# A change to a kernel

A Trainium2 kernel in Tile. Each change is traced through the code before it is run; then its result is given, and at the end why.

## The inputs

From the reference program:

~~~python
D_MODEL = 1024
BATCH = 1
SEQ = 512
DEPTH = 2
CHUNK = 64
N_A_LAYERS = DEPTH // 2
N_B_LAYERS = DEPTH - N_A_LAYERS
MLA_HEADS = 8
Q_LORA = 384
KV_LORA = 256
NOPE_DIM = 128
ROPE_DIM = 64
V_DIM = 128
ROPE_THETA = 10000.0
Q_BLOCK = 128
B_HEADS = 16
B_HEAD_DIM = 64
LEFT_CHUNKS = 8
BAND = (LEFT_CHUNKS + 1) * CHUNK
MAX_REL = 256
REL_TABLE = MAX_REL + CHUNK
D_FF = -(-8 * D_MODEL // (3 * 256)) * 256
EPS = 1e-6
DEPTH_2 = 1
N_HEADS = 8
HEAD_DIM = 64
N_KV_GROUPS = 2
HEADS_PER_GROUP = N_HEADS // N_KV_GROUPS
ATTN_WIDTH = N_HEADS * HEAD_DIM
KV_WIDTH = N_KV_GROUPS * HEAD_DIM
CMP_BLOCK = 32
CMP_STRIDE = 16
CMP_HIDDEN = 128
SEL_BLOCK = 64
SEL_TOP = 16
WINDOW = 512
Q_CHUNK = 64
FORCE_BONUS = 1.0e4
NEG_INF = -1.0e30
CONV_CH = 512
CONV_WIDTH = 31
FFN_DIM = 2816
FFN_CONV_WIDTH = 3
NORM_EPS = 1e-6
IN_SIZES = (ATTN_WIDTH, KV_WIDTH, KV_WIDTH, KV_WIDTH, KV_WIDTH, KV_WIDTH, KV_WIDTH,
            3 * N_HEADS, 2 * CONV_CH, 2 * D_MODEL)
N_IN = sum(IN_SIZES)
def setup_inputs(seed=0):
    out = dict(first_inputs(seed))
    for name, value in second_inputs(seed + 1).items():
        if name != "x":
            out[name + "_2"] = value
    return out
def setup_inputs(seed=0):
    import zlib
    import numpy as np
    out = dict(_drawn_inputs(seed))
    spreads = {}
    factors = {'norm1_g_2': 4.783,
     'cmp_pe_k_2': 8.0,
     'cmp_pe_v_2': 7.585,
     'cmp_k_w1_2': 5.377,
     'cmp_k_w2_2': 5.47,
     'conv_dw_b_2': 8.0,
     'conv_ln_g_2': 5.845,
     'conv_ln_b_2': 22.098,
     'norm2_g_2': 2.827,
     'ffn_dw_b_2': 7.447}
    for name, (base, spread) in spreads.items():
        noise = np.random.default_rng([zlib.crc32(name.encode()), seed]).standard_normal(out[name].shape)
        drawn = base * np.exp(spread * noise) if base else spread * noise
        out[name] = __import__('jax').numpy.asarray(drawn.astype(out[name].dtype))
    for name, factor in factors.items():
        out[name] = (out[name] * factor).astype(out[name].dtype)
    return out
~~~

## The kernel

This version passes the check below. Parts that the changes do not touch are left out, as marked.

~~~python
import math
from contextlib import ExitStack, contextmanager
import concourse.bass as bass
import concourse.tile as tile
from concourse import mybir
from concourse.masks import make_identity
F32 = mybir.dt.float32
F32R = mybir.dt.float32r
I32 = mybir.dt.int32
AF = mybir.ActivationFunctionType
ALU = mybir.AluOpType
AX = mybir.AxisListType
PSUM = bass.MemoryType.PSUM
PE, ACT, DVE, POOL = (getattr(mybir.EngineType, e) for e in ("PE", "Activation", "DVE", "Pool"))
BOUND = PE, ACT, DVE, POOL
P = 128
S = 512
D = 1024
NT = S // P
NK = D // P
FF = 2816
NF = FF // P
EPS = 1e-6
NEG = -1.0e30
MLA_H, Q_LORA, KV_LORA, NOPE, ROPE, VD = 8, 384, 256, 128, 64, 128
B_H, HD = 16, 64
N_H, G, J = 8, 2, 4
NCMP = 32
CONV_CH, CONV_W = 512, 31
PAD = CONV_W - 1
STEPS_MLA = dict(step="PFPTFTFTPFPT", lag=2)
STEPS_CHUNKED = dict(step="PFPTFTPFTFPT", lag=3)
STEPS_NSA = dict(step="FFPTFPTFPTPT", lag=4, tlag=1)
BANKS = {"a": 3, "s": 2, "t": 2, "o": 1}
ACC0, ACC1, FFN_PS = "ssto", "aaat", "aa"
TURNS = (0.25, 0.7)
class Net:
    def __init__(self, ctx, tc, A, out):
        self.tc, self.nc, self.A, self.out = tc, tc.nc, A, out
        pool = lambda name, **k: ctx.enter_context(tc.tile_pool(name=name, **k))
        self.const = pool("const", bufs=1)
        self.wp = pool("wp", bufs=1)
        self.xp = pool("xp", bufs=1)
        self.scrp = pool("scrp", bufs=1)
        self.smallp = pool("smallp", bufs=8)
        self.psp = pool("psp", bufs=1, space=PSUM)
        self.n = 0
        nc = self.nc
        self.ident = self.const.tile([P, P], F32, name="ident")
        make_identity(nc, self.ident)
        self.nhalf = self.const.tile([P, 1], F32, name="nhalf")
        nc.gpsimd.memset(self.nhalf, -0.5)
        self.X = [self.xp.tile([P, D], F32, name=f"X{t}") for t in range(NT)]
        self.xH = self.xL = None
# ... lines 55 to 57 left out
    def order(self, *engines):
        traced = self.nc.cur_bb.bb.instructions
        n = len(traced)
        yield
        for i in traced[n:]:
            if i.engine in engines:
                if i.engine in self.prev:
                    self.tc.add_manual_dep(
                        i, self.prev[i.engine].name,
                        mybir.DependencyInfo(mybir.DependencyClass.NoSync, mybir.DependencyReason.DATA),
                        reason="order")
                self.prev[i.engine] = i
    def weave(self, main, fill):
        total, done, i = sum(c for c, _ in fill), 0.0, 0
        with self.order(PE):
            for n, f in enumerate(main):
                f()
                while i < len(fill) and done + fill[i][0] / 2 <= total * (n + 1) / len(main):
                    done += fill[i][0]
                    fill[i][1]()
                    i += 1
            for c, f in fill[i:]:
                f()
    def nm(self, s):
        self.n += 1
        return f"{s}_{self.n}"
    def ps(self, tag):
        bufs = BANKS[tag]
        return self.psp.tile([P, 512], F32, tag=tag, bufs=bufs, name=self.nm("ps" + tag))
    def scr(self, cols=512, dtype=F32):
        return self.scrp.tile([P, 512], dtype, tag="scr", bufs=6, name=self.nm("scr"))[:, :cols]
    def small(self, cols=1):
        return self.smallp.tile([P, 4], F32, tag="sm", bufs=24, name=self.nm("sm"))[:, :cols]
    def gain(self, src, cols=D):
        t = self.scrp.tile([P, D], F32, tag="gain", bufs=2, name=self.nm("gain"))
        self.nc.sync.dma_start(t[:, :cols], src.to_broadcast([P, cols]))
        return t
    def split(self, H, L, src, scale=None):
        if scale is not None:
            self.nc.scalar.activation(H, src, AF.Copy, scale=scale)
            self.nc.vector.scalar_tensor_tensor(L, src, scale, H.bitcast(F32), op0=ALU.mult, op1=ALU.subtract)
            return
        self.nc.scalar.copy(H, src)
        self.nc.vector.tensor_sub(L, src, H.bitcast(F32))
    def wload(self, *a):
        return self.fetch(*a)()
    def fetch(self, src, shape, gains=None):
# ... lines 105 to 107 left out
        raw = self.wp.tile([P, 1024], F32, tag="raw", bufs=2, name=self.nm("raw"))
        H = self.wp.tile([P, 1024], F32R, tag="wH", bufs=5, name=self.nm("wH"))
        L = self.wp.tile([P, 1024], F32R, tag="wL", bufs=5, name=self.nm("wL"))
# ... lines 111 to 113 left out
        def parts():
            if gains is None:
                self.split(H[:, :n], L[:, :n], raw[:, :n])
            else:
                for i in range(a):
                    g = gains[:, i:i + 1]
                    nc.scalar.activation(H3[:, i], raw3[:, i], AF.Copy, scale=g)
                    nc.vector.scalar_tensor_tensor(
                        L3[:, i], raw3[:, i], g, H3[:, i].bitcast(F32), op0=ALU.mult, op1=ALU.subtract)
            return H3, L3
        return parts
    def mm3(self, ps, sH, sL, mH, mL, first, last):
        nc = self.nc
        nc.tensor.matmul(ps, sH, mH, start=first, stop=False)
        nc.tensor.matmul(ps, sH, mL, start=False, stop=False)
        nc.tensor.matmul(ps, sL, mH, start=False, stop=last)
# ... lines 130 to 142 left out
    def projT(self, items, nk, xH, xL, segs=((0, S),)):
        for lo, hi in segs:
            for ps, wH, wL in items:
                for k in range(nk):
                    self.mm3(ps[:, lo:hi], wH(k), wL(k), xH(k)[:, lo:hi], xL(k)[:, lo:hi], k == 0, k == nk - 1)
    def rstd(self, ms, more=0.0):
        r = self.small()
        self.nc.gpsimd.tensor_scalar(r, ms, more, EPS, op0=ALU.add, op1=ALU.add)
        self.nc.gpsimd.tensor_tensor(r, r, self.nhalf, op=ALU.pow)
        return r
    def load_x(self, t):
        for h in range(2):
            c = slice(h * 512, (h + 1) * 512)
            self.nc.sync.dma_start(self.X[t][:, c], self.A["x"][t * P:(t + 1) * P, c])
    def new_xT(self):
        self.xH = self.xp.tile([P, NK, S], F32R, tag="xH", name=self.nm("xH"))
        self.xL = self.xp.tile([P, NK, S], F32R, tag="xL", name=self.nm("xL"))
    def xh(self, k):
        return self.xH[:, k]
    def xl(self, k):
        return self.xL[:, k]
    def prenorm(self, t, g):
# ... lines 165 to 167 left out
        def norm():
# ... lines 169 to 173 left out
            for h in range(2):
                xn.append(self.scr())
                xs = self.X[t][:, h * 512:(h + 1) * 512]
                if g is None:
                    if h:
                        nc.scalar.activation(xn[h], xs, AF.Copy, scale=r)
                    else:
                        nc.vector.tensor_scalar(xn[h], xs, r, None, op0=ALU.mult)
                else:
                    nc.vector.scalar_tensor_tensor(xn[h], xs, r, g[:, h * 512:(h + 1) * 512], op0=ALU.mult, op1=ALU.mult)
        def turn():
            for h in range(2):
                ps = self.ps("s")
                for k in range(4):
                    nc.tensor.transpose(ps[:, k * P:(k + 1) * P], xn[h][:, k * P:(k + 1) * P], self.ident)
                ps4 = ps.rearrange("p (k c) -> p k c", k=4)
                self.split(self.xH[:, 4 * h:4 * h + 4, tok], self.xL[:, 4 * h:4 * h + 4, tok], ps4)
        return norm, turn
    class Down:
        def __init__(self, net, nk, sH, sL, src):
            self.net, self.nk, self.sH, self.sL, self.src = net, nk, sH, sL, src
            self.acc, self.w, self.begun = [[None] * NT, [None] * NT], {}, {}
        def load(self, h, c):
            if (h, c) not in self.w:
                self.w[h, c] = self.net.wload(self.src(h, c), (2, 512))
        def block(self, h, c, t):
            done = self.begun.get((h, c, t), 0)
            tok = slice(t * P, (t + 1) * P)
            H, L = self.w[h, c]
            for n in range(done, 6):
                i, n = divmod(n, 3)
                k = 2 * c + i
                s, w = (self.sH, self.sH, self.sL)[n](k)[:, tok], (H, L, H)[n][:, i]
                yield lambda s=s, w=w, k=k, n=n: self.net.nc.tensor.matmul(
                    self.acc[h][t], s, w, start=k + n == 0, stop=k == self.nk - 1 and n == 2)
        def all(self, h, c, t):
            for f in self.block(h, c, t):
                f()
        def early(self, chunks, tiles):
            out = []
            for c in chunks:
                self.load(0, c)
                for t in tiles:
                    if self.acc[0][t] is None:
                        self.acc[0][t] = self.net.ps("a")
                    out += [(2.0, f) for f in self.block(0, c, t)]
                    self.begun[0, c, t] = 6
            return out
# ... lines 222 to 250 left out
    def down_norm(self, d, post_g, then):
# ... lines 252 to 255 left out
        def sq(t, ps, i):
            nc.scalar.activation(self.scr(), ps, AF.Square, scale=1.0 / 32, accum_out=ms[t][:, i:i + 1])
        def half(t, ps, h=0):
            sq(t, ps, h)
            nc.vector.tensor_mul(ps, ps, post_g[:, h * 512:(h + 1) * 512])
        def done(t, p0, p1):
            half(t, p1, 1)
            r = self.rstd(ms[t][:, 0:1], ms[t][:, 1:2])
            for h, ps in enumerate((p0, p1)):
                x = self.X[t][:, h * 512:(h + 1) * 512]
                nc.vector.scalar_tensor_tensor(x, ps, r, x, op0=ALU.mult, op1=ALU.add)
            return then(t)
        self.down(d, half, done)
    def down_add(self, d, then):
        nc = self.nc
        then = then()
        def half(t, ps, h=0):
            c = slice(h * 512, (h + 1) * 512)
            nc.vector.tensor_add(self.X[t][:, c], self.X[t][:, c], ps)
        def done(t, p0, p1):
            half(t, p1, 1)
            return then(t)
        self.down(d, half, done)
    def ffn(self, wa, wb, wd, fin, conv=None):
        nc = self.nc
        with self.tc.tile_pool(name=self.nm("ffn"), bufs=1) as fp:
            fH = fp.tile([P, NF, S], F32R, name=self.nm("fH"))
            fL = fp.tile([P, NF, S], F32R, name=self.nm("fL"))
            def finish(f, pa, pb):
                if conv is None:
                    s = self.scr()
                    nc.scalar.activation(s, pa, AF.Silu)
                    o = self.scr()
                    nc.vector.tensor_mul(o, s, pb)
                else:
                    us = []
                    for ps, c in ((pa, f), (pb, NF + f)):
                        u = self.scr()
                        nc.scalar.activation(u, ps, AF.Identity, scale=conv[:, c, 2:3], bias=conv[:, c, 3:4])
                        for d in (1, 2):
                            nc.vector.scalar_tensor_tensor(
                                u[:, d:], ps[:, :S - d], conv[:, c, 2 - d:3 - d], u[:, d:], op0=ALU.mult, op1=ALU.add)
                        us.append(u)
                    nc.scalar.activation(us[0], us[0], AF.Silu)
                    o = us[0]
                    nc.vector.tensor_mul(o, us[0], us[1])
                self.split(fH[:, f], fL[:, f], o)
            f = 0
            while f < NF:
                n = 2 if f == 0 else 1
                items = []
                for g in range(f, f + n):
                    for w in (wa, wb):
                        H, L = self.wload(w(g), (NK, P))
                        items.append((self.ps(ACC1[len(items)] if n > 1 else FFN_PS[len(items)]),
                                      lambda k, H=H: H[:, k], lambda k, L=L: L[:, k]))
                if f == 0:
                    self.first_group(items)
                else:
                    self.projT(items, NK, self.xh, self.xl)
                for g in range(n):
                    finish(f + g, items[2 * g][0], items[2 * g + 1][0])
                f += n
            fin(self.Down(self, NF, lambda k: fH[:, k], lambda k: fL[:, k], wd))
    def attend(self, ap, scores, bias, gate, pv, first, last):
        nc = self.nc
        st = {}
        def front(i):
            if i == 0:
                st["r"] = [self.small(NT) for _ in range(3)]
                st["s"], st["b"] = [], bias()
            mn, sm, rc = st["r"]
            n = (i + 1) * P
            c = slice(i, i + 1)
            ps = self.ps("s")[:, :n]
            scores(i, ps)
            si = ap.tile([P, n], F32, tag=f"s{i}", bufs=2, name=self.nm("s"))
            nc.vector.tensor_tensor_reduce(si, ps, st["b"][:, S - n:], op0=ALU.add, op1=ALU.min, scale=1.0,
                                           scalar=-NEG, accum_out=mn[:, c])
            nc.scalar.activation(si, si, AF.Exp, scale=-1.0, bias=mn[:, c], accum_out=sm[:, c])
            nc.vector.reciprocal(rc[:, c], sm[:, c])
            if gate is None:
                nc.vector.tensor_scalar(si, si, rc[:, c], None, op0=ALU.mult)
            elif i == NT - 1:
                nc.vector.tensor_mul(rc[:, c], rc[:, c], gate(i))
                nc.scalar.activation(si, si, AF.Copy, scale=rc[:, c])
            else:
                nc.vector.tensor_scalar(si, si, rc[:, c], gate(i), op0=ALU.mult, op1=ALU.mult)
            st["s"].append(si)
        def turn(j):
            n = S - j * P
            pt = self.ps("t")[:, :n]
            for i in range(j, NT):
                nc.tensor.transpose(pt[:, (i - j) * P:(i - j + 1) * P], st["s"][i][:, j * P:(j + 1) * P], self.ident)
            pH = ap.tile([P, n], F32R, tag=f"pH{j}", name=self.nm("pH"))
            pL = ap.tile([P, n], F32R, tag=f"pL{j}", name=self.nm("pL"))
            self.split(pH, pL, pt)
            st[j] = pH, pL
        def back(j):
            pv(j, *st.pop(j), j * P, first and j == 0, last and j == NT - 1)
        call = lambda f, i: (lambda: f(i))
        return [[call(f, i) for i in range(NT)] for f in (front, turn, back)]
    def attention(self, units, fill, step, lag, tlag=0, extra=lambda h: []):
        n = len(units)
        todo = {x: iter([f for u in units for f in u[i]]) for i, x in enumerate("FTP")}
        todo["T"] = iter([None] * tlag + [f for u in units for f in u[1]])
        todo["P"] = iter([None] * lag + [f for u in units for f in u[2]])
        for h in range(-1, n):
            order = "FFFF" if h < 0 else step if h < n - 1 else "TPTPTPTPTPTPPPPPPP"
            pieces = [next(todo[x], None) for x in order]
            self.weave(extra(h) + [f for f in pieces if f], fill(h))
    def stack_q(self, ap, ps, half, scale=1.0, bufs=4):
        nc = self.nc
        q = ap.tile([P, S], F32R, tag="qs", bufs=bufs, name=self.nm("qs"))
        r = slice(64 * half, 64 * half + 64)
        o = slice(64 - 64 * half, 128 - 64 * half)
        nc.scalar.activation(q[r], ps[r], AF.Copy, scale=scale)
        nc.vector.scalar_tensor_tensor(q[o], ps[r], scale, q[r].bitcast(F32), op0=ALU.mult, op1=ALU.subtract)
        return q
    def stack_k(self, ap, ps, half, bufs, dma=True):
        nc = self.nc
        kA = ap.tile([P, S], F32R, tag="kA", bufs=bufs, name=self.nm("kA"))
        kB = ap.tile([P, S], F32R, tag="kB", bufs=bufs, name=self.nm("kB"))
        r = slice(64 * half, 64 * half + 64)
        o = slice(64 - 64 * half, 128 - 64 * half)
        nc.scalar.copy(kA[r], ps[r])
        nc.vector.tensor_sub(kB[r], ps[r], kA[r].bitcast(F32))
        if dma:
            nc.gpsimd.dma_start(kA[o], kA[r])
            nc.gpsimd.dma_start(kB[o], kB[r])
        else:
            nc.scalar.copy(kA[o], ps[r])
            nc.vector.tensor_sub(kB[o], ps[r], kA[r].bitcast(F32))
        return kA, kB
    def scores64(self, q, kA, kB):
        nc = self.nc
        def f(i, ps):
            n = (i + 1) * P
            qi = q[:, i * P:(i + 1) * P]
            nc.tensor.matmul(ps, qi, kA[:, :n], start=True, stop=False)
            nc.tensor.matmul(ps, qi, kB[:, :n], start=False, stop=True)
        return f
    def pv64(self, po, v):
        nc = self.nc
        def f(j, pH, pL, lo, first, last):
            nc.tensor.matmul(po[:, lo:], v(j), pH, start=first, stop=False)
            nc.tensor.matmul(po[:, lo:], v(j), pL, start=False, stop=last)
        return f
    def merge64(self, po, o, half):
        nc = self.nc
        r = slice(64 * half, 64 * half + 64)
        x = slice(64 - 64 * half, 128 - 64 * half)
        nc.scalar.copy(o[r], po[x])
        return nc.vector.tensor_add(o[r], o[r], po[r])
    def rope_tables(self, ap):
        nc, A = self.nc, self.A
        n = NT * 32
        pos_i = ap.tile([P, NT], I32, name="pos_i")
        nc.sync.dma_start(pos_i, A["positions"])
        pos = ap.tile([P, NT], F32, name="pos")
        nc.vector.tensor_copy(pos, pos_i)
        inv = ap.tile([P, 32], F32, name="inv")
        nc.sync.dma_start(inv, A["inv_freq"].to_broadcast([P, 32]))
        ang = self.scr(n)
        for t in range(NT):
            nc.vector.tensor_scalar(ang[:, t * 32:(t + 1) * 32], inv, pos[:, t:t + 1], None, op0=ALU.mult)
        MAGIC = 12582912.0
        INV2PI = 1.0 / (2.0 * math.pi)
        C = (6.28125, 0.0019340515136718750, 2.0 * math.pi - 6.28125 - 0.0019340515136718750)
        res = []
        for name, quarter in (("cos", 0.25), ("sin", 0.0)):
            k = self.scr(n)
            r = ap.tile([P, n], F32, name="r" + name)
            nc.vector.tensor_scalar(k, ang, INV2PI, quarter, op0=ALU.mult, op1=ALU.add)
            nc.vector.tensor_scalar(k, k, MAGIC, None, op0=ALU.add)
            nc.vector.tensor_scalar(k, k, MAGIC, None, op0=ALU.subtract)
            nc.vector.scalar_tensor_tensor(r, k, -C[0], ang, op0=ALU.mult, op1=ALU.add)
            for c in C[1:]:
                nc.vector.scalar_tensor_tensor(r, k, -c, r, op0=ALU.mult, op1=ALU.add)
            if quarter:
                nc.vector.tensor_scalar(r, r, math.pi / 2, None, op0=ALU.add)
# ... lines 437 to 440 left out
    def rope(self, dst, src, cos, sin, h):
        nc = self.nc
        bc = lambda a: a.unsqueeze(1).to_broadcast([P, h, 32])
        t1, t2 = src[:, :, 0:32], src[:, :, 32:64]
        m = self.scr(2 * h * 32).rearrange("p (s h f) -> p s h f", s=2, h=h)
        nc.vector.tensor_mul(dst[:, :, 0:32], t1, bc(cos))
        nc.vector.tensor_mul(dst[:, :, 32:64], t2, bc(cos))
        nc.vector.tensor_mul(m[:, 0], t2, bc(sin))
        nc.vector.tensor_mul(m[:, 1], t1, bc(sin))
        nc.vector.tensor_sub(dst[:, :, 0:32], dst[:, :, 0:32], m[:, 0])
        nc.vector.tensor_add(dst[:, :, 32:64], dst[:, :, 32:64], m[:, 1])
    def mla(self, post_g, then):
        nc, A = self.nc, self.A
        scale = -(NOPE + ROPE) ** -0.5
        with self.tc.tile_pool(name="mla", bufs=1) as ap:
            cH = ap.tile([P, 6, S], F32R, name="cH")
            cL = ap.tile([P, 6, S], F32R, name="cL")
            def low_rank(t, w, m, n, tag):
                p = self.ps(tag)
                tok = slice(t * P, (t + 1) * P)
                for k in range(NK):
                    H, L = w[k // m]
                    self.mm3(p[:, :n], self.xh(k)[:, tok], self.xl(k)[:, tok], H[:, k % m], L[:, k % m],
                             k == 0, k == NK - 1)
                return p
            def normed(out, p, n, g):
                ms = self.small()
                nc.scalar.activation(self.scr(n), p[:, :n], AF.Square, scale=n ** -0.5, accum_out=ms)
                nc.vector.scalar_tensor_tensor(out, p[:, :n], self.rstd(ms), g, op0=ALU.mult, op1=ALU.mult)
            def turn(t, src, lo):
                ps = self.ps("t")
                for b in range(3):
                    nc.tensor.transpose(ps[:, b * P:(b + 1) * P], src[:, b * P:(b + 1) * P], self.ident)
                tok = slice(t * P, (t + 1) * P)
                self.split(cH[:, lo:lo + 3, tok], cL[:, lo:lo + 3, tok],
                           ps[:, :384].rearrange("p (b c) -> p b c", b=3))
# ... lines 477 to 497 left out
            mask = self.scrp.tile([P, D], F32, tag="gain", bufs=2, name="cmask")[:, :S]
            nc.gpsimd.memset(mask, 0.0)
            nc.gpsimd.memset(mask[0:64, S - 64:], -NEG)
            wr = [self.wload(A["mla_wqr"][:, 0:2], (2, 512)), self.wload(A["mla_wqr"][:, 2:3], (1, 512))]
            w = [self.wload(A["mla_wa2"][:, 3 * c:min(3 * c + 3, NK)], (min(3, NK - 3 * c), 320)) for c in range(3)]
            kA, kB = cH[:, 5], cL[:, 5]
            qr = ap.tile([P, MLA_H, S], F32R, name="qr")
            for t in range(NT):
# ... lines 506 to 508 left out
                kr = n[:, 256:].rearrange("p (h f) -> p h f", h=2)
                self.rope(kr[:, 0:1], p[:, 256:320].unsqueeze(1), cos[:, t], sin[:, t], 1)
                nc.vector.tensor_copy(kr[:, 1:2], kr[:, 0:1])
                turn(t, n, 3)
                tok = slice(t * P, (t + 1) * P)
                p = self.ps("a")
                for k in range(3):
                    H, L = wr[k // 2]
                    self.mm3(p, cH[:, k, tok], cL[:, k, tok], H[:, k % 2], L[:, k % 2], k == 0, k == 2)
                rot = self.scr()
                self.rope(rot.rearrange("p (h f) -> p h f", h=8), p.rearrange("p (h f) -> p h f", h=8),
                          cos[:, t], sin[:, t], 8)
                ps = self.ps("t")
                for b in range(4):
                    nc.tensor.transpose(ps[:, b * P:(b + 1) * P], rot[:, b * P:(b + 1) * P], self.ident)
                ps4 = ps.rearrange("p (b c) -> p b c", b=4)
                for half in range(2):
                    r = slice(64 * half, 64 * half + 64)
                    o = slice(64 - 64 * half, 128 - 64 * half)
                    nc.scalar.activation(qr[r, half::2, tok], ps4[r], AF.Copy, scale=scale)
                    nc.vector.scalar_tensor_tensor(qr[o, half::2, tok], ps4[r], scale,
                                                   qr[r, half::2, tok].bitcast(F32), op0=ALU.mult, op1=ALU.subtract)
            self.new_xT()
            oH, oL = self.xH, self.xL
            W, Q, K, V, st = {}, {}, {}, {}, {}
            def load(hp):
                W[hp] = self.wload(A["mla_wqn"][hp], (3, 256)), self.wload(A["mla_wkv"][hp], (2, 512))
            def qk_unit(h):
                hp, e = divmod(h, 2)
                def one(what, k, n):
                    nk, base, off = ((3, 0, e * 128), (2, 3, e * 256))[what]
                    if k + n == 0:
                        st[what] = self.ps("a")
                    H, L = W[hp][what]
                    nc.tensor.matmul(st[what], (H, L, H)[n][:, k, off:off + P], (cH, cH, cL)[n][:, base + k], start=k + n == 0,
                                     stop=k == nk - 1 and n == 2)
                    if k == nk - 1 and n == 2:
                        H, L = [ap.tile([P, S], F32R, tag="qk"[what] + x, bufs=2, name=self.nm("qk")) for x in "HL"]
                        self.split(H, L, st[what], (scale, None)[what])
                        (Q, K)[what][h] = H, L
                return [(2.0, lambda what=what, k=k, n=n: one(what, k, n))
                        for what in range(2) for k in range((3, 2)[what]) for n in range(3)]
            def v_unit(hp, t2):
                def one(t, k, n):
                    if t + k + n == 0:
                        st["v"] = self.ps("a")
                    if t + k + n + t2 == 0:
                        for e in range(2):
                            V[2 * hp + e] = [ap.tile([P, NT, P], F32R, tag="v" + x, bufs=3, name=self.nm("v"))
                                             for x in "HL"]
                    p = st["v"]
                    pp = p[:, t * 256:t * 256 + 256].rearrange("p (h c) -> p h c", h=2)
                    H, L = W[hp][1]
                    w = (H, L, H)[n].rearrange("p k (h c) -> p k h c", h=2)[:, k, :, 128:]
                    lo = (2 * t2 + t) * P
                    nc.tensor.matmul(pp, (cH, cH, cL)[n][:, 3 + k, lo:lo + P], w, start=k + n == 0,
                                     stop=k == 1 and n == 2)
                    if t == 1 and k == 1 and n == 2:
                        for e in range(2):
                            vH, vL = V[2 * hp + e]
                            self.split(vH[:, 2 * t2:2 * t2 + 2], vL[:, 2 * t2:2 * t2 + 2],
                                       p.rearrange("p (t c) -> p t c", t=2)[:, :, e * 128:(e + 1) * 128])
                return [(1.0, lambda t=t, k=k, n=n: one(t, k, n)) for t in range(2) for k in range(2) for n in range(3)]
            def head(h):
                def scores(i, ps):
                    n, q = (i + 1) * P, slice(i * P, (i + 1) * P)
                    nc.tensor.matmul(ps, qr[:, h, q], kA[:, :n], start=True, stop=False)
                    nc.tensor.matmul(ps, qr[:, h, q], kB[:, :n], start=False, stop=False)
                    self.mm3(ps, Q[h][0][:, q], Q[h][1][:, q], K[h][0][:, :n], K[h][1][:, :n], False, True)
                def pv(j, pH, pL, lo, first, last):
                    if first:
                        st["o"] = self.ps("o")
                    vH, vL = V[h]
                    self.mm3(st["o"][:, lo:], vH[:, j], vL[:, j], pH, pL, first, last)
                    if last:
                        self.split(oH[:, h], oL[:, h], st["o"])
                return self.attend(ap, scores, lambda: mask, None, pv, True, True)
            def fill(h):
                if h < 0:
                    return qk_unit(1) + v_unit(0, 0) + v_unit(0, 1)
                if h + 2 >= MLA_H:
                    return d.early(((0, 1), (2,))[h + 2 - MLA_H], (0, 1, 2))
                if h % 2 == 0:
                    load(h // 2 + 1)
                return qk_unit(h + 2) + v_unit(h // 2 + 1, h % 2)
            d = self.Down(self, MLA_H, lambda k: oH[:, k], lambda k: oL[:, k], lambda h, c: A["mla_wo"][h, c])
            load(0)
            for _, f in qk_unit(0):
                f()
            self.attention([head(h) for h in range(MLA_H)], fill, **STEPS_MLA)
            self.down_norm(d, post_g, then)
    def chunked(self, post_g, then):
        nc, A = self.nc, self.A
        with self.tc.tile_pool(name="chk", bufs=1) as ap:
            gk = self.smallp.tile([P, NK], F32, tag="gk", bufs=1, name="gk")
            gq = self.smallp.tile([P, NK], F32, tag="gq", bufs=1, name="gq")
            nc.sync.dma_start(gk, A["kv_src_g"])
            nc.sync.dma_start(gq, A["pre1_g"])
            oH = ap.tile([P, NK, S], F32R, name="o1H")
            oL = ap.tile([P, NK, S], F32R, name="o1L")
            qs, ks, vs, ws, os = {}, {}, {}, {}, {}
            def qk_load(h):
                n, g = (("wq1", gq), ("wk1", gk))[h % 2]
                ws[h] = self.wload(A[n][h // 2], (NK, P), g)
            def qk_unit(h):
                def one(k, n):
                    if k + n == 0:
                        ws[h] += (self.ps("a"),)
                    H, L, p = ws[h]
                    nc.tensor.matmul(p, (H, H, L)[n][:, k], (self.xh(k), self.xl(k), self.xh(k))[n],
                                     start=k + n == 0, stop=k == NK - 1 and n == 2)
                    if k == NK - 1 and n == 2:
                        for e in range(2):
                            if h % 2:
                                ks[h - 1 + e] = self.stack_k(ap, p, e, 4)
                            else:
                                qs[h + e] = self.stack_q(ap, p, e, -0.125)
                        del ws[h]
                return [(2.0, lambda k=k, n=n: one(k, n)) for k in range(NK) for n in range(3)]
            def v_load(hq):
                ws[hq, "v"] = [self.wload(A["wv1"][hq, c], (4, 256), gk[:, 4 * c:4 * c + 4]) for c in range(2)]
            def v_unit(hq, t):
                tok = slice(t * P, (t + 1) * P)
                def one(k, n):
                    if k + n == 0:
                        ws[hq, "p"] = self.ps("a")[:, :256]
                    if k + n + t % 2 == 0:
                        if hq % 2:
                            v = ap.tile([P, D], F32R, tag="v", bufs=2, name=self.nm("v"))
                        else:
                            v = self.scrp.tile([P, D], F32R, tag="gain", bufs=2, name=self.nm("v"))
                        vs[hq, t // 2] = v.rearrange("p (t h c) -> p t h c", t=2, h=4)
                    H, L = ws[hq, "v"][k // 4]
                    p = ws[hq, "p"]
                    nc.tensor.matmul(p, (self.xh(k), self.xl(k))[n // 2][:, tok], (H, L, H)[n][:, k % 4],
                                start=k + n == 0, stop=k == NK - 1 and n == 2)
                    if k == NK - 1 and n == 2:
                        vt = vs[hq, t // 2][:, t % 2]
                        self.split(vt[:, :, 0:64], vt[:, :, 64:128], p.rearrange("p (h c) -> p h c", h=4))
                return [(1.0, lambda k=k, n=n: one(k, n)) for k in range(NK) for n in range(3)]
            def head(h):
                hq, e = divmod(h, 4)
                def bias():
                    b = ap.tile([P, S], F32, tag="bias", bufs=2, name=self.nm("bias"))
                    nc.sync.dma_start(b, A["rel"][h])
                    nc.scalar.activation(b, b, AF.Copy, scale=-1.0)
                    nc.gpsimd.memset(b[0:64, S - 64:], -NEG)
                    return b
                def scores(i, ps):
                    self.scores64(qs[h], *ks[h])(i, ps)
                def pv(j, *a):
                    if j == 0:
                        os["p"] = self.ps("o")
                        if h % 2 == 0:
                            os["o"] = self.scr()
                    self.pv64(os["p"], lambda j: vs[hq, j // 2][:, j % 2, e])(j, *a)
                    if j == NT - 1:
                        self.merge64(os["p"], os["o"], h % 2)
                        if h % 2:
                            self.split(oH[:, h // 2], oL[:, h // 2], os["o"])
                return self.attend(ap, scores, bias, None, pv, True, True)
            for h in (0, 1):
# ... lines 671 to 705 left out
    def compress(self, cp, st, w1s):
        nc = self.nc
        w1 = cp.tile([P, 16, P], F32, tag="w1", bufs=1, name=self.nm("w1"))
# ... lines 709 to 715 left out
        hid = cp.tile([P, 64], F32, tag="hid", bufs=2, name=self.nm("hid"))
        nc.scalar.activation(hid, ph[:, :64], AF.Gelu_apprx_tanh, bias=b)
        return hid
    def nsa_block(self, then):
        nc, A = self.nc, self.A
        with ExitStack() as es:
            op = es.enter_context(self.tc.tile_pool(name="nsa_o", bufs=1))
            o2 = [op.tile([P, S], F32, name=f"o2_{c}") for c in range(4)]
            cw = op.tile([P, 4, CONV_W + 3], F32, name="cw")
            z2 = op.tile([P, 4, S], F32, name="z2")
            zs = [op.tile([P, PAD + S], F32, tag="z", bufs=4, name=f"z{c}") for c in range(4)]
            att = ExitStack()
            ap = att.enter_context(self.tc.tile_pool(name="nsa", bufs=1))
            def tproj(c, segs=((0, S),)):
                w = self.wload(A["win_t"][c], (NK, P))
                p = self.ps("a")
                self.projT([(p, lambda k: w[0][:, k], lambda k: w[1][:, k])], NK, self.xh, self.xl, segs)
                return p
            TQ, TKC, TVC, TKS, TU, TGM = 0, 4, 5, 6, 7, 15
            dist = ap.tile([P, S], F32, name="dist")
            nc.gpsimd.iota(dist, pattern=[[1, S]], base=-384, channel_multiplier=-1,
                           allow_small_or_imprecise_dtypes=True)
            nc.gpsimd.affine_select(dist, dist, pattern=[[-1, S]], compare_op=ALU.is_ge, fill=NEG,
                                    base=384, channel_multiplier=1)
            distc = ap.tile([P, NT, NCMP], F32, name="distc")
            nc.gpsimd.iota(distc, pattern=[[-P, NT], [16, NCMP]], base=31, channel_multiplier=-1,
                           allow_small_or_imprecise_dtypes=True)
            nc.gpsimd.affine_select(distc, distc, pattern=[[P, NT], [-16, NCMP]], compare_op=ALU.is_ge, fill=NEG,
                                    base=-31, channel_multiplier=1)
            valid = ap.tile([P, NT], F32, name="valid")
            nc.gpsimd.memset(valid, 1.0)
            nc.gpsimd.affine_select(valid, valid, pattern=[[P, NT]], compare_op=ALU.is_ge, fill=0.0,
                                    base=-31, channel_multiplier=1)
            quad = ap.tile([P, J], F32, name="quad")
            nc.gpsimd.memset(quad, 0.0)
            for j in range(J):
                nc.gpsimd.memset(quad[32 * j:32 * j + 32, j:j + 1], 1.0)
            def glu(c):
                gate_in(c, tproj(TU + c), tproj(TU + 4 + c))
            def gate_in(c, pa, pg):
                sg = self.scr()
                nc.scalar.activation(sg, pg, AF.Tanh, scale=0.5)
                nc.gpsimd.memset(zs[c][:, :PAD], 0.0)
                nc.vector.scalar_tensor_tensor(zs[c][:, PAD:], sg, 1.0, pa, op0=ALU.add, op1=ALU.mult)
            def conv(c):
                nc.vector.tensor_scalar(z2[:, c], zs[c][:, 0:S], cw[:, c, 0:1], cw[:, c, CONV_W:CONV_W + 1],
                                        op0=ALU.mult, op1=ALU.add)
                for w in range(1, CONV_W):
                    nc.vector.scalar_tensor_tensor(z2[:, c], zs[c][:, w:w + S], cw[:, c, w:w + 1], z2[:, c],
                                                   op0=ALU.mult, op1=ALU.add)
            kcd = ap.tile([P, G * NCMP], F32, name="kcd")
            vcp = ap.tile([P, G, J, P], F32R, name="vcp")
            nc.sync.dma_start(cw, A["conv_w"])
            nc.gpsimd.tensor_scalar(cw[:, :, 0:CONV_W], cw[:, :, 0:CONV_W], 0.5, None, op0=ALU.mult)
            with self.tc.tile_pool(name="cmp", bufs=1) as cp:
                sts = []
# ... lines 772 to 775 left out
                for i in range(2):
                    st = cp.tile([P, G + 1, 528], F32, name=self.nm("st"))
                    nc.gpsimd.memset(st[:, :G, 511:], 0.0)
                    nc.gpsimd.memset(st[:, G], 0.0)
                    nc.sync.dma_start(st[:, G, 0:32:2], A[("cmp_pe_k", "cmp_pe_v")[i]])
                    for g in range(G):
# ... lines 782 to 786 left out
                w2k = cp.tile([P, P], F32, name="w2k")
                for e in range(2):
                    nc.sync.dma_start(w2k[:, 64 * e:64 * e + 64], A["cmp_k_w2"])
                w2v = cp.tile([P, 64], F32, name="w2v")
# ... lines 791 to 796 left out
                for g in range(G):
# ... lines 798 to 803 left out
                    nc.vector.tensor_tensor(vq, p[:, :64].unsqueeze(1).to_broadcast([P, J, 64]),
                                            quad.unsqueeze(2).to_broadcast([P, J, 64]), op=ALU.mult)
                    self.split(vcp[:, g, :, 0:64], vcp[:, g, :, 64:128], vq)
            gates = ap.tile([P, NT, 24], F32, name="gates")
            vS = ap.tile([P, NT, G, P], F32R, name="vS")
            vW = ap.tile([P, NT, G, P], F32R, name="vW")
            wn = [self.wload(A["win_n"][c], (2, 408)) for c in range(4)]
            pkw = self.ps("s")
            for t in range(NT):
                tok = slice(t * P, (t + 1) * P)
                p = self.ps("a")
                for k in range(NK):
                    H, L = wn[k // 2]
# ... lines 817 to 824 left out
                nc.scalar.activation(gates[:, t], p[:, 384:408], AF.Tanh, scale=0.5)
                nc.gpsimd.tensor_scalar(gates[:, t], gates[:, t], 0.5, 0.5, op0=ALU.mult, op1=ALU.add)
            kw_t = ap.tile([P, S], F32, name="kw_t")
            nc.vector.tensor_copy(kw_t, pkw)
            ks_t = ap.tile([P, S], F32, name="ks_t")
            nc.scalar.copy(ks_t, tproj(TKS))
            conv(0)
            with self.tc.tile_pool(name="att2", bufs=1) as tp:
                K, q, os, cmp = {}, {}, {}, {}
                def keys(g, br):
                    K[g, br] = self.stack_k(tp, (ks_t, kw_t)[br - 1], g, 2, False)
                def queries(g, pr):
                    def f(p):
                        for e in range(2):
                            q[g, 2 * pr + e] = self.stack_q(tp, p, e, -0.125)
                    return f
                def unit(c, then):
                    H, L = self.wload(A["win_t"][c], (NK, P))
                    st = []
                    def one(k, n):
                        if k + n == 0:
                            st.append(self.ps("a"))
                        nc.tensor.matmul(st[0], (H, L, H)[n][:, k], (self.xh(k), self.xh(k), self.xl(k))[n],
                                         start=k + n == 0, stop=k == NK - 1 and n == 2)
                        if k == NK - 1 and n == 2:
                            then(st[0])
                    return [(2.0, lambda k=k, n=n: one(k, n)) for k in range(NK) for n in range(3)]
                def compressed(g):
                    pc = self.ps("s")
                    for j in range(J):
                        for i in range(NT):
                            c = (i * J + j) * NCMP
                            nc.tensor.matmul(pc[:, c:c + NCMP], q[g, j][:, i * P:(i + 1) * P].bitcast(F32),
                                             kcd[:, g * NCMP:(g + 1) * NCMP], start=True, stop=True)
                    sc = self.scr()
                    sc4 = sc.rearrange("p (i j n) -> p i j n", i=NT, j=J)
                    pc4 = pc.rearrange("p (i j n) -> p i j n", i=NT, j=J)
                    for j in range(J):
                        nc.vector.scalar_tensor_tensor(sc4[:, :, j], distc, 2.0 ** -(4 * g + j + 1), pc4[:, :, j],
                                                       op0=ALU.mult, op1=ALU.subtract)
                    s16 = sc.rearrange("p (r n) -> p r n", n=NCMP)
                    mx = tp.tile([P, 16], F32, tag="mxc", bufs=2, name=self.nm("mxc"))
                    sm = tp.tile([P, 16], F32, tag="smc", bufs=2, name=self.nm("smc"))
                    bc = lambda a: a.unsqueeze(2).to_broadcast([P, 16, NCMP])
                    nc.vector.tensor_reduce(mx, s16, axis=AX.X, op=ALU.max)
                    nc.vector.tensor_sub(s16, s16, bc(mx))
                    nc.scalar.activation(sc, sc, AF.Exp)
                    nc.vector.tensor_reduce(sm, s16, axis=AX.X, op=ALU.add)
                    nc.vector.reciprocal(sm, sm)
                    sm4 = sm.rearrange("p (i j) -> p i j", i=NT)
                    nc.vector.tensor_mul(sm4, sm4, gates[:, :, 12 * g:12 * g + 12:3])
                    nc.vector.tensor_mul(sm4, sm4, valid.unsqueeze(2).to_broadcast([P, NT, J]))
                    nc.vector.tensor_mul(s16, s16, bc(sm))
                    cmp[g] = sc
                def compressed_turn(g):
                    pt = self.ps("t")
                    for i in range(NT):
                        nc.tensor.transpose(pt[:, i * P:(i + 1) * P], cmp[g][:, i * P:(i + 1) * P], self.ident)
                    pc = self.scrp.tile([P, D], F32R, tag="gain", bufs=2, name=self.nm("pc"))
                    pc = pc[:, :S], pc[:, S:]
                    self.split(*pc, pt)
                    cmp[g] = pc
                def att_unit(u):
                    g, j, br = u // 8, u // 2 % 4, 1 + u % 2
                    h = 4 * g + j
                    v = (vS, vW)[br - 1]
                    def bias():
                        if br == 1:
                            os["b"] = tp.tile([P, S], F32, tag="alibi", bufs=2, name=self.nm("alibi"))
                            nc.scalar.activation(os["b"], dist, AF.Copy, scale=-2.0 ** -(h + 1))
                        return os["b"]
                    def scores(i, ps):
                        self.scores64(q[g, j], *K[g, br])(i, ps)
                    def pv(jj, pH, pL, lo, first, last):
                        if first:
                            os["p"] = self.ps("o")
                        po = os["p"]
                        self.pv64(po, lambda x: v[:, x, g])(jj, pH, pL, lo, first, False)
                        if last:
                            for n in range(2):
                                nc.tensor.matmul(po, vcp[:, g, j], cmp[g][n], start=False, stop=n == 1)
                            os["last"] = self.merge64(po, o2[h // 2], j % 2)
                    return self.attend(tp, scores, bias, lambda i: gates[:, i, 3 * h + br:3 * h + br + 1],
                                       pv, br == 1, br == 2)
                def glu_units(c):
                    st = []
                    return (lambda: unit(TU + c, st.append),
                            lambda: unit(TU + 4 + c, lambda p: gate_in(c, st[0], p)))
                for br in (1, 2):
                    keys(0, br)
                for pr in range(2):
                    queries(0, pr)(tproj(TQ + pr))
                g1, g2, g3 = (glu_units(c) for c in (1, 2, 3))
                work = [lambda: unit(TQ + 2, queries(1, 0)), g1[1], lambda: unit(TQ + 3, queries(1, 1)), *g2, *g3]
                half = []
                def fill(h):
                    if h < 0:
                        return g1[0]()
                    if h > 13:
                        return []
                    if h % 2 == 0:
                        half[:] = work[h // 2]()
                        return half[:12]
                    return half[12:]
                def extra(h):
                    if h == 6:
                        keys(1, 1)
                    if h == 7:
                        keys(1, 2)
                    return {0: [lambda: compressed(0)], 2: [lambda: compressed_turn(0)], 8: [lambda: compressed(1)],
                            10: [lambda: compressed_turn(1)]}.get(h, [])
                self.attention([att_unit(u) for u in range(16)], fill, extra=extra, **STEPS_NSA)
                last = os["last"]
            att.close()
            yp = es.enter_context(self.tc.tile_pool(name="yp", bufs=1))
            half = lambda n: yp.tile([P, 4, S], F32R, tag="half", bufs=2, name=self.nm(n))
            oH, oL = half("oH"), half("oL")
            for c in range(4):
                self.split(oH[:, c], oL[:, c], o2[c])
            t2 = lambda n, dtype=F32: yp.tile([P, S], dtype, tag="t2", bufs=20, name=self.nm(n))
            def gate(c, n):
                gt = t2(n)
                nc.scalar.activation(gt, tproj(TGM + c), AF.Tanh, scale=0.5)
                return gt
            def branch(gt, f, b, sH, sL):
                w = self.wload(A["wbr"][b, f], (4, P))
                p = self.ps("a")
                self.projT([(p, lambda k: w[0][:, k], lambda k: w[1][:, k])], 4,
                           lambda k: sH[:, k], lambda k: sL[:, k])
                nc.vector.scalar_tensor_tensor(gt, gt, 1.0, p, op0=ALU.add, op1=ALU.mult)
            ma, gb = [], []
            for f in range(NK):
                ma.append(gate(f, "ga"))
                branch(ma[f], f, 0, oH, oL)
            for f in range(NK - 2):
                gb.append(gate(NK + f, "gb"))
            with self.tc.issue_after(last.ins):
                for c in (1, 2, 3):
                    conv(c)
            zn = [op.tile([P, PAD + S], F32, tag="z", bufs=4, name=f"zn{t}")[:, :S] for t in range(NT)]
            yH, yL = half("yH"), half("yL")
            for t in range(NT):
                ps = self.ps("s")
                for c in range(4):
                    nc.tensor.transpose(ps[:, c * P:(c + 1) * P], z2[:, c, t * P:(t + 1) * P], self.ident)
                st = self.smallp.tile([P, 8], F32, tag="bn", bufs=4, name=self.nm("bn"))
                nc.vector.bn_stats(st[:, 0:6], ps)
                nc.vector.bn_aggr(st[:, 6:8], st[:, 0:6])
                r = self.rstd(st[:, 7:8])
                nc.vector.tensor_scalar(zn[t], ps, st[:, 6:7], r, op0=ALU.subtract, op1=ALU.mult)
            for c in range(4):
                ps = self.ps("t")
# ... lines 977 to 982 left out
            for f in range(NK - 2, NK):
                gb.append(gate(NK + f, "gb"))
            m = []
            for f in range(NK):
# ... lines 987 to 992 left out
    def run(self, stop=99):
        nc, A = self.nc, self.A
        self.new_xT()
        def done():
            for t in range(NT):
                nc.sync.dma_start(self.out[t * P:(t + 1) * P], self.X[t])
        def norm_with(src):
            def start():
                g = None if src is None else self.gain(src)
                return lambda t: self.prenorm(t, g)
            return start
# ... lines 1004 to 1009 left out
        def back(post_g, then):
            def fin(*a):
                self.new_xT()
                self.down_norm(*a, post_g, then)
            return fin
# ... lines 1015 to 1026 left out
        cw = self.smallp.tile([P, 2 * NF, 4], F32, tag="fcw", bufs=1, name="ffn_cw")
        nc.sync.dma_start(cw, A["ffn_conv"])
        def final():
            fg = self.gain(A["final_g"])
            return lambda t: (lambda: last(t, fg), lambda: None)
        def last(t, fg):
            ms = self.small(2)
            for h in range(2):
                nc.scalar.activation(self.scr(), self.X[t][:, h * 512:(h + 1) * 512], AF.Square,
                                     scale=1.0 / 32, accum_out=ms[:, h:h + 1])
            r = self.rstd(ms[:, 0:1], ms[:, 1:2])
            for h in range(2):
                c = slice(h * 512, (h + 1) * 512)
                y = self.scr()
                nc.vector.scalar_tensor_tensor(y, self.X[t][:, c], r, fg[:, c], op0=ALU.mult, op1=ALU.mult)
                nc.sync.dma_start(self.out[t * P:(t + 1) * P, c], y)
        self.ffn(lambda f: A["w_up2"][f], lambda f: A["w_up2"][NF + f], lambda h, c: A["w_down2"][h, c],
                 lambda *a: self.down_add(*a, final), conv=cw)
        self.pend[3][0]()
def layout(i):
# ... lines 1047 to 1049 left out
    def cols(w, n):
        K, M = w.shape
        return c(w.reshape(K // P, P, M // n, n).transpose(2, 1, 0, 3))
    def rows(w, k, n):
        K, M = w.shape
        return c(w.reshape(K // (k * P), k, P, M // n, n).transpose(3, 0, 2, 1, 4))
# ... lines 1056 to 1098 left out
def kernel(**inputs):
# ... lines 1100 to 1104 left out
    A = {k[3:-5]: nc.dram_tensor(k, v.shape, mybir.dt.from_np(v.dtype), kind="ExternalInput").ap()
         for k, v in arrays.items()}
    out = nc.dram_tensor("out_0_dram", (S, D), F32, kind="ExternalOutput").ap()
# ... lines 1108 to 1112 left out
~~~

## The check

Each version is built for the chip and then run in the instruction-level simulator with its race detector on. The run must end, and the outputs must be finite and agree with the reference within bounds. A version can fail by a data race, a semaphore race, a deadlock, NaN or inf, wrong values, a read of memory that it has not written, or a refusal by the build. The simulator fills memory that was never written with NaN and refuses most reads of bytes that still belong to an earlier tile. Tile gives a tile its slot at its first write; tiles of one tag take their slots in the order in which the code first writes them, while other ready work may be reordered; a deadlock over slots is found when the kernel is built.

## Change 1, to the kernel above

~~~diff
--- before.py
+++ after.py
@@ -340,7 +340,7 @@
                 nc.vector.tensor_mul(rc[:, c], rc[:, c], gate(i))
                 nc.scalar.activation(si, si, AF.Copy, scale=rc[:, c])
             else:
-                nc.vector.tensor_scalar(si, si, rc[:, c], gate(i), op0=ALU.mult, op1=ALU.mult)
+                nc.gpsimd.tensor_scalar(si, si, rc[:, c], gate(i), op0=ALU.mult, op1=ALU.mult)
             st["s"].append(si)
         def turn(j):
             n = S - j * P
@@ -577,7 +577,7 @@
                     self.mm3(ps, Q[h][0][:, q], Q[h][1][:, q], K[h][0][:, :n], K[h][1][:, :n], False, True)
                 def pv(j, pH, pL, lo, first, last):
                     if first:
-                        st["o"] = self.ps("o")
+                        st["o"] = self.ps("oa"[h % 2])
                     vH, vL = V[h]
                     self.mm3(st["o"][:, lo:], vH[:, j], vL[:, j], pH, pL, first, last)
                     if last:
~~~

### Trace

1. The diff has two hunks.
   - Hunk 1, `attend.front`: the gated multiply of `si` for i = 0..2 moves from VectorE to GpSimd. Its operands are `si` [128, n], `rc[:, c]` and `gate(i)`.
   - Hunk 2, `mla` head `pv`: the accumulator `st["o"]` takes tag "o" (1 bank) on even heads and tag "a" (3 banks) on odd heads. Its shape stays [128, 512] F32.

2. Hunk 1, legality. Could an operand lie in PSUM, which the Trainium skill's page on PSUM closes to GpSimd? `si = ap.tile(...)` comes from an SBUF pool, `rc` from `self.small(NT)` in `smallp`, and `gate(i)` is a slice of `gates`, also SBUF. Both scalars are [P, 1] F32. `rstd` already runs `nc.gpsimd.tensor_scalar(r, ms, more, EPS, ...)` with a pointer `more`. Nothing here is illegal.

3. Hunk 1, ordering. The readers of `si` are the transposes in `turn`; the writers before it are the Exp activation and `reciprocal` for `rc`. All are tiles tracked by Tile, which emits the cross-engine waits. The branch only runs when `gate` is given, so MLA and chunked attention (`gate` None) do not reach it. In NSA, GpSimd has no instruction waiting on a later `turn`, so no new cycle shows.

4. Hunk 2, banks. `BANKS = {"a": 3, "s": 2, "t": 2, "o": 1}` adds to 8 banks and is unchanged. The competition inside tag "a" changes. Its other MLA users in the attention phase are `qk_unit`, `v_unit` and `d.early`.

5. When is each head's first `pv` issued? With `step="PFPTFTFTPFPT"` there are 4 P per trip, and `lag=2` puts two Nones in front.
   - Trip h=0: None, None, head 0 j=0, j=1.
   - Trip h=1: head 0 j=2, j=3, head 1 j=0, j=1. Head 1 holds one "a" bank from here until its split in trip 2.
   - Trip h=6: head 5 j=2, j=3, head 6 j=0, j=1.
   - Trip h=7, order "TPTPTPTPTPTPPPPPPP": 34 entries less 28 used leaves six: head 6 j=2, j=3, then head 7 j=0..3.

6. Middle trips: can "a" jam there? `fill(h)` for h below 6 gives `qk_unit(h + 2)` and `v_unit`, each filling one bank at a time, and each is evacuated by `self.split` once its group ends. One odd head plus such groups fits in 3 banks, since a group's evacuation does not need the odd head to end. These trips run on.

7. Trip h=6: `fill(6)` returns `d.early((0, 1), (0, 1, 2))`. It runs `self.acc[0][t] = self.net.ps("a")` for t = 0, 1, 2, so three "a" tiles. Head 5's "a" tile may still be live at the start. Fill is 36 items over 12 main pieces, about 3 each; tile t=2 is first written at item 12, after main piece 4. Head 5's j=3 is main piece 3 of "PFP", so its split can free a bank before then. By the end of trip 6 all three "a" banks hold `acc[0][0..2]`.

8. When do those three end? `block` has `stop=k == self.nk - 1 and n == 2` with nk = MLA_H = 8, so k = 7. Early work covers chunks 0, 1 and, in trip 7, 2: k = 0..5. Chunk 3 (k = 6, 7) is left to `self.down_norm(d, post_g, then)`, called after `self.attention`. The body of `down` is left out, but the stationary operand for k = 7 is `oH[:, 7]`/`oL[:, 7]` by `lambda k: oH[:, k]`, whatever order `down` takes.

9. Trip h=7: head 7 is odd, so at j=0 `"oa"[7 % 2]` is "a". Could it find a free slot? It is a fourth "a" tile, first written after the three accumulators, and none of them has been read out. It waits for one of `acc[0][0..2]` to be released. That release follows the k = 7 matmuls, which read `oH[:, 7]`. The only writer of that slice ahead of those matmuls is `self.split(oH[:, h], oL[:, h], st["o"])` after head 7's last `pv`. The cycle is closed: head 7's tile → accumulator release → `oH[:, 7]` → head 7's tile.

10. Does reordering escape it? Slots of one tag go in the order of first writes as written, and `self.order(PE)` also chains the PE instructions in the weaves. The accumulators of trip 6 therefore stay ahead of head 7. Before the change head 7 used the separate "o" bank, freed by head 6's split, which needs no accumulator.

11. Weighing: hunk 1 raises no fault. Hunk 2 yields a circular wait over the "a" slots in the last MLA head, independent of timing. The forecast is that the build finds a slot deadlock before any value is computed.

Verdict before the run: it deadlocks (chance of passing: 3 in 100).

### Result

The version deadlocked.

~~~text
DeadlockException: Deadlock detected!
Tile gain_736_3895 (needed by I-3896, InstDMACopy from kernel.py::93) is waiting for a slot of tag 'gain' of pool 'scrp' (bufs=2); all of that tag's slots are held by gain_441_1966, gain_442_1968.
Tile psa_433_1932 (needed by I-1933, InstMatmult from kernel.py::127) is waiting for a slot of tag 'a' of pool 'psp' (bufs=3); all of that tag's slots are held by psa_391_1748, psa_392_1749, psa_393_1750.
Tile raw_504_2264 (needed by I-2267, InstDMACopy from kernel.py::113) is waiting for a slot of tag 'raw' of pool 'wp' (bufs=2); all of that tag's slots are held by raw_464_2077, raw_500_2257.
Tile wH_465_2078 (needed by I-2081, InstTensorCopy from kernel.py::100) is waiting for a slot of tag 'wH' of pool 'wp' (bufs=5); all of that tag's slots are held by wH_422_1886, wH_445_1990, wH_456_2036, wH_459_2066, wH_462_2072.
If the tiles on a line above must be live at the same time, raise bufs= for their tag or give some of them another tag.
  line 1108, in kernel: with tile.TileContext(nc) as tc, ExitStack() as ctx:
~~~

## Trying a fix

Step 9 found this fault: `psa_433_1932` is head 7's accumulator, and `psa_391_1748`, `psa_392_1749` and `psa_393_1750` are the three of `d.early`. Only the last head's tag is at fault, so head 7 has to take "o" again; heads 1, 3 and 5 can keep "a".

~~~diff
--- before.py
+++ after.py
@@ -578,5 +578,5 @@
                 def pv(j, pH, pL, lo, first, last):
                     if first:
-                        st["o"] = self.ps("oa"[h % 2])
+                        st["o"] = self.ps("oa"[h % 2 if h < MLA_H - 1 else 0])
                     vH, vL = V[h]
                     self.mm3(st["o"][:, lo:], vH[:, j], vL[:, j], pH, pL, first, last)
~~~

Head 7 now waits only for head 6's split, which needs no projection accumulator. Head 5 is the last odd head on "a"; its final `pv` is main piece 3 of trip 6, before the third early accumulator is first written after piece 5. The bank total stays 8. The remaining risk is a fault in the NSA part that the stopped build hid, chiefly the GpSimd multiply with two pointer scalars; its operands all lie in SBUF, so that risk is small. Chance of passing: 90 in 100.

The patched version passed the check.

The pass shows that taking head 7 off "a" is enough: heads 1, 3 and 5 build and run there, though the version was not run on a chip. The patch cures the fault and gives up one part of the change, since head 7 waits for head 6's split on "o" again. The GpSimd multiply passed along with it, but no run tested it alone.

## Why change 1 failed

By Tile's slot order, as the check states it, a tile of tag "a" that finds every bank taken waits for a release, and at least one release must not depend on what the waiting tile produces. Before the change "o" kept the heads' accumulators apart from the sums that `d.early` leaves open, so head 7 needed only head 6's split.

On a chip. The build stops while the instructions are being ordered, so no program exists and nothing reaches a chip.

The trace in hindsight. The forecast was right, by the real cause. Steps 8 and 9 decided it, and they hold.

Step 7 is false in "after main piece 4". In `weave`, the item at index 12 needs 24 + 1 <= 72 * (n + 1) / 12, so n + 1 = 5: it is issued after the fifth piece. Head 5's last `pv` is the third piece, so the conclusion stands. The 34, 28 and 6 of step 5 recount correctly.

Step 6 is false in "a group's evacuation does not need the odd head to end". The V tiles have `bufs=3`, and in trip 2 the split of `v_unit(2, 0)` writes `V[4]`, which needs the slot of `V[1]`, free only after head 1's last `pv`. That `pv` is the trip's third piece, well before the V group starts, so no cycle forms.

Step 8 leaned on the unseen `down`, but its printed operands suffice. The `order` of step 10 is printed; only lines 55 to 57, just above it, are left out. The patched version keeps the GpSimd multiply of step 3 and passes, which agrees with that step.

To carry over. When a PSUM accumulator moves to a tag shared with sums opened early, count the tiles of that tag that are live at its first write. If they hold every bank, at least one of them must be able to end without what that accumulator produces.
